# A change to a kernel

A Trainium2 kernel in Tile. Each change is traced through the code before it is run; then its result is given, and at the end why.

## The inputs

From the reference program:

~~~python
D_MODEL = 1024
BATCH = 1
SEQ = 1024
DEPTH = 1
A_HEADS = 8
A_KV_HEADS = 2
A_HEAD_DIM = 64
IDX_HEADS = 8
IDX_DIM = 64
TOPK_MAX = 256
B_HEADS = 8
B_HEAD_DIM = 64
A_WIDTH = A_HEADS * A_HEAD_DIM
B_WIDTH = B_HEADS * B_HEAD_DIM
MIX_WIDTH = A_WIDTH + B_WIDTH
A_KV_WIDTH = A_KV_HEADS * A_HEAD_DIM
IDX_Q_WIDTH = IDX_HEADS * IDX_DIM
IN_SPLITS = (A_WIDTH, A_KV_WIDTH, A_KV_WIDTH, IDX_Q_WIDTH, IDX_DIM, IDX_HEADS,
             B_WIDTH, B_WIDTH, B_WIDTH, B_HEADS)
IN_COLS = sum(IN_SPLITS)
Q_BLOCK = 128
N_GROUPS = 4
EXPERTS_PER_GROUP = 8
N_EXPERTS = N_GROUPS * EXPERTS_PER_GROUP
TOPK_EXPERT = 2
D_FF_EXPERT = D_MODEL // 4
N_MOD = 6
EPS = 1e-6
kernel_name = 'hymba_dsa_fox_hmoe_adaln_block'
_drawn_inputs = setup_inputs
def setup_inputs(seed: int = 0) -> dict:
    key = jax.random.key(seed)
    ks = jax.random.split(key, 20)
    f32 = jnp.float32
    nrm = lambda k, shape, s: jax.random.normal(k, shape, f32) * s
    return {
        'x': nrm(ks[0], (BATCH, SEQ, D_MODEL), 1.0),
        'c': nrm(ks[1], (BATCH, D_MODEL), 1.0),
        'w_ada': nrm(ks[2], (DEPTH, D_MODEL, N_MOD * D_MODEL), 0.5 * D_MODEL ** -0.5),
        'b_ada': nrm(ks[3], (DEPTH, N_MOD * D_MODEL), 0.01),
        'g_mix': 1.0 + nrm(ks[4], (DEPTH, D_MODEL), 0.01),
        'w_in': nrm(ks[5], (DEPTH, D_MODEL, IN_COLS), D_MODEL ** -0.5),
        'b_forget': jax.random.uniform(ks[6], (DEPTH, B_HEADS), f32, 1.0, 4.0),
        'g_out_a': 1.0 + nrm(ks[7], (DEPTH, A_WIDTH), 0.01),
        'g_out_b': 1.0 + nrm(ks[8], (DEPTH, B_WIDTH), 0.01),
        'w_out': nrm(ks[9], (DEPTH, MIX_WIDTH, D_MODEL), MIX_WIDTH ** -0.5),
        'g_ffn': 1.0 + nrm(ks[10], (DEPTH, D_MODEL), 0.01),
        'w_group': nrm(ks[11], (DEPTH, D_MODEL, N_GROUPS), D_MODEL ** -0.5),
        'b_group': nrm(ks[12], (DEPTH, N_GROUPS), 0.01),
        'w_router': nrm(ks[13], (DEPTH, N_GROUPS, D_MODEL, EXPERTS_PER_GROUP), D_MODEL ** -0.5),
        'b_router': nrm(ks[14], (DEPTH, N_GROUPS, EXPERTS_PER_GROUP), 0.01),
        'w_gate': nrm(ks[15], (DEPTH, N_EXPERTS, D_MODEL, D_FF_EXPERT), D_MODEL ** -0.5),
        'w_up': nrm(ks[16], (DEPTH, N_EXPERTS, D_MODEL, D_FF_EXPERT), D_MODEL ** -0.5),
        'w_down': nrm(ks[17], (DEPTH, N_EXPERTS, D_FF_EXPERT, D_MODEL), D_FF_EXPERT ** -0.5),
        'g_final': 1.0 + nrm(ks[18], (D_MODEL,), 0.01),
    }
def setup_inputs(seed=0):
    import zlib
    import numpy as np
    out = dict(_drawn_inputs(seed))
    spreads = {}
    factors = {'g_mix': 3.462,
     'g_out_a': 8.0,
     'g_out_b': 8.0,
     'g_ffn': 7.948,
     'b_group': 8.0,
     'b_router': 8.0,
     'g_final': 5.816}
    for name, (base, spread) in spreads.items():
        noise = np.random.default_rng([zlib.crc32(name.encode()), seed]).standard_normal(out[name].shape)
        drawn = base * np.exp(spread * noise) if base else spread * noise
        out[name] = __import__('jax').numpy.asarray(drawn.astype(out[name].dtype))
    for name, factor in factors.items():
        out[name] = (out[name] * factor).astype(out[name].dtype)
    return out
~~~

## The kernel

This version passes the check below. Parts that the changes do not touch are left out, as marked.

~~~python
from contextlib import ExitStack
import concourse.bass as bass
import concourse.tile as tile
from concourse import mybir
from concourse._compat import with_exitstack
from concourse.masks import make_identity
F32 = mybir.dt.float32
F32R = mybir.dt.float32r
BF = mybir.dt.bfloat16
I32 = mybir.dt.int32
U16 = mybir.dt.uint16
AF = mybir.ActivationFunctionType
OP = mybir.AluOpType
AX = mybir.AxisListType
D = 1024
L = 1024
NT = 8
NK = 8
WIN = 2896
C_AQ, C_AK, C_AV, C_IQ, C_IK, C_IW, C_BQ, C_BK, C_BV, C_BF = (
# ... lines 21 to 25 left out
NE = 32
FF = 256
FAR = 4096
def dap(t, off, ap):
    return bass.AP(tensor=t.tensor, offset=t.offset + off, ap=ap)
@with_exitstack
def hymba_block(ctx: ExitStack, tc: tile.TileContext, x, c, w_ada, b_ada, g_mix, w_in, b_forget,
                g_out_a, g_out_b, w_out, g_ffn, w_group, b_group, w_router, b_router, w_gate, w_up,
                w_down, g_final, out, dbg=None, stop=None):
    nc = tc.nc
    V, S, G, T, Q = nc.vector, nc.scalar, nc.gpsimd, nc.tensor, nc.sync
    dbg = dbg or {}
    const = ctx.enter_context(tc.tile_pool(name="const", bufs=1))
    upool = ctx.enter_context(tc.tile_pool(name="u", bufs=1))
# ... lines 40 to 48 stand in the diff
        return i
    at = {}
    ko = tc.keep_in_program_order
    def paced(i):
        return after(i, at["pace"]) if "pace" in at else i
    def mm(*a, **k):
        i = tc.keep_in_program_order(T.matmul(*a, **k))
        at["pe"] = i
        return i
    def tr(*a):
        i = tc.keep_in_program_order(T.transpose(*a))
        at["pe"] = i
        return i
    def half(name, dt=F32, shape=(128, 512)):
        return small.tile(list(shape), dt, name=name, tag="half", bufs=3)
    def ps1(name, shape=(128, 512), dt=F32):
        return psum.tile(list(shape), dt, name=name, tag="p", bufs=4)
    def ps2(name, shape=(128, 1024), dt=F32):
        return psum.tile(list(shape), dt, name=name, tag="m", bufs=2)
    def sm(name, shape, dt=F32, bufs=2):
        return small.tile(list(shape), dt, name=name, tag=name, bufs=bufs)
# ... lines 70 to 76 stand in the diff
        load_x(i)
    identf = const.tile([128, 128], F32, name="identf")
    make_identity(nc, identf)
    identb = const.tile([128, 128], BF, name="identb")
    V.tensor_copy(identb, identf)
    ones = const.tile([128, 128], F32, name="ones")
# ... lines 83 to 85 left out
    G.affine_select(diag, diag, pattern=[[-1, 128]], compare_op=OP.is_ge, fill=-BIG, base=0,
                    channel_multiplier=1)
    diagT = const.tile([128, 128], BF, name="diagT")
    V.memset(diagT, 0.0)
    G.affine_select(diagT, diagT, pattern=[[1, 128]], compare_op=OP.is_ge, fill=-BIG, base=0,
                    channel_multiplier=-1)
    ct = const.tile([128, 8], F32, name="ct")
    Q.dma_start(ct, dap(c, 0, [[8, 128], [1, 8]]))
    vt = const.tile([32, 128], F32, name="vt")
    Q.dma_start(vt[0:8], dap(g_mix, 0, [[128, 8], [1, 128]]))
    Q.dma_start(vt[8:12], dap(g_out_a, 0, [[128, 4], [1, 128]]))
    Q.dma_start(vt[12:16], dap(g_out_b, 0, [[128, 4], [1, 128]]))
    Q.dma_start(vt[16:24], dap(g_ffn, 0, [[128, 8], [1, 128]]))
    Q.dma_start(vt[24:32], dap(g_final, 0, [[128, 8], [1, 128]]))
    bfg = const.tile([128, 1], F32, name="bfg")
    Q.dma_start(bfg[96:104], dap(b_forget, 0, [[1, 8], [1, 1]]))
    bt = half("bt", shape=(16, 128))
    Q.dma_start(bt, dap(b_ada, 0, [[128, 16], [1, 128]]))
# ... lines 104 to 109 left out
        V.tensor_scalar(v, ssq, inv, EPS, op0=OP.mult, op1=OP.add)
        V.tensor_scalar(b, v.bitcast(I32), 1, None, op0=OP.logical_shift_right)
# ... lines 112 to 120 left out
    def ada_load(sec, rows=range(8)):
        ws = []
        for j in rows:
            w = u("wada")
            Q.dma_start(w, dap(w_ada, j * 6144 + sec * 1024, [[8 * 6144, 128], [1, 1024]]))
            ws.append(w)
        return ws
    def split(raw, name, shape=(128, 1024), eng=None, pin=False):
        hi = u(name + "h", F32R, shape)
        lo = u(name + "l", F32R, shape)
        two = S.activation(hi, raw, AF.Copy), (eng or V).tensor_sub(lo, raw, hi.bitcast(F32))
# ... lines 132 to 134 left out
        return hi, lo
# ... lines 136 to 149 left out
        ko(S.activation(xt[i], xt[i], AF.Copy, scale=rs[:, i:i + 1]))
# ... lines 151 to 166 left out
    S.activation(cs, ct, AF.Exp, scale=-1.0)
    V.tensor_scalar(cs, cs, 1.0, None, op0=OP.add)
# ... lines 169 to 191 left out
    for j in range(8):
        for q in range(4 if j == 7 else 1):
            sl = slice(q * 256, (q + 1) * 256) if j == 7 else slice(0, 1024)
# ... lines 195 to 208 left out
    for k in range(NK):
        hi, lo, t = u(f"hh{k}", F32R), u(f"hl{k}", F32R), u("ht")
        ko(S.activation(hi, xT[k], AF.Identity, scale=A[:, k:k + 1], bias=Sh[:, k:k + 1]))
        ko(V.tensor_scalar(t, xT[k], A[:, k:k + 1], Sh[:, k:k + 1], op0=OP.mult, op1=OP.add))
        shift(k + 2)
        ko((G if k in (1, 3, 5) else V).tensor_sub(lo, t, hi.bitcast(F32)))
# ... lines 215 to 220 left out
    PASSES = ((0, 0), (0, 1), (1, 0))
    def load_w(name, runs, pin=False):
        res = []
        for j in range(2):
            raw = u(name + "r", shape=(128, 4, 256))
# ... lines 226 to 248 left out
        for hf in range(2):
# ... lines 250 to 252 left out
    for hf in range(2):
        sl = slice(hf * 512, (hf + 1) * 512)
        p = pk[hf]
        S.activation(K1[0:64, sl], p[0:64], AF.Copy)
        S.activation(K1[64:128, sl], p[0:64], AF.Copy)
        V.tensor_sub(K2[0][0:64, sl], p[0:64], K1[0:64, sl].bitcast(F32))
        V.tensor_sub(K2[1][64:128, sl], p[0:64], K1[0:64, sl].bitcast(F32))
        S.activation(tz[64:128, sl], p[64:128], AF.Copy)
# ... lines 261 to 264 left out
    for i, t, o in ((7, k76, 0), (6, k76, 1024), (5, k543, 0), (4, k543, 768), (3, k543, 1408),
                    (2, half("k2", BF, (128, 1024)), 0)):
        key[i] = t[:, o:o + (i + 1) * 128]
    def index_group(g, w=None):
        w = w or load_w("wiq", [(C_IQ + g * 256, 256)])
        Q1 = {}
        for m in range(2):
# ... lines 272 to 274 left out
            for n0, n in ((256, 256), (512, 512)):
                p = proj_T(lambda k, a: w(k, a, slice(m * 128, (m + 1) * 128)), n0, n)
                sl = slice(n0, n0 + n)
                S.activation(Q1[e][0:64, sl], p[0:64, :n], AF.Copy)
                S.activation(Q1[o][64:128, sl], p[64:128, :n], AF.Copy)
                V.tensor_sub(Q1[e][64:128, sl], p[0:64, :n], Q1[e][0:64, sl].bitcast(F32))
                V.tensor_sub(Q1[o][0:64, sl], p[64:128, :n], Q1[o][64:128, sl].bitcast(F32))
        return Q1
    def index_scores(Q1, i):
        w_ = (i + 1) * 128
        if i not in score:
            if i == 2:
                both = u("score24")
                score[2], score[4] = both[:, 0:384], both[:, 384:1024]
            else:
                score[i] = u(f"score{i}", shape=(128, w_))
        for h in sorted(Q1):
# ... lines 292 to 303 left out
            else:
                last = V.scalar_tensor_tensor(score[i], r, wv, score[i], op0=OP.mult, op1=OP.add)
        if h == 7:
            ko(G.affine_select(score[i][:, i * 128:], score[i][:, i * 128:], pattern=[[-1, 128]],
                               compare_op=OP.is_ge, fill=NEG, base=0, channel_multiplier=1))
            S.activation(key[i], halves(i)[:, :, 1].bitcast(BF), AF.Copy)
            dump(f"score{i}", score[i])
        return last
    Q1 = index_group(0, wiq)
    iw = const.tile([128, 64], F32, name="iw")
    p = ps1("piw")
    for i in range(NT):
        T.transpose(p[:, i * 8:(i + 1) * 8], tz[64:72, i * 128:(i + 1) * 128], identf[64:72, 64:72])
# ... lines 317 to 324 stand in the diff
        return t
    def vblock(j, t):
        b = j * NT + t
        return VT[b // 5][:, b % 5]
    def v_load(g):
# ... lines 330 to 332 left out
        for k0 in range(0, NK, kk):
            raw = u("wvr", shape=(128, kk, ng))
            o = 0
            for c0, n in VG[g]:
                Q.dma_start(raw[:, :, o:o + n], dap(w_in, k0 * 128 * WIN + c0, [[WIN, 128], [128 * WIN, kk], [1, n]]))
                o += n
            parts.append(split(raw, "wv", (128, kk, ng), G, True))
        return kk, ng, parts
    def v_tile(g, wv, t, hook=None):
# ... lines 342 to 344 left out
        for k in range(NK):
            for a, b in PASSES:
                at["mm"] = T.matmul(p[:, :ng], hT[a][k][:, t * 128:(t + 1) * 128], parts[k // kk][b][:, k % kk, :],
# ... lines 348 to 351 left out
        for z in range(ng // 128):
            S.activation(vblock(2 * g + z, t).rearrange("p (h d) -> p h d", d=64)[:, 0:3:2],
                         p[:, z * 128:(z + 1) * 128].rearrange("p (h d) -> p h d", d=64), AF.Copy)
    VT = [vtile(j) for j in range(4)]
    w1 = load_w("wiq", [(C_IQ + 256, 256)])
# ... lines 357 to 359 left out
    todo = list(range(NT))
    for i in range(2, NT):
        index_scores(Q1, i)
        if i == 3:
            Q1b = index_group(1, w1)
        if i > 3 and todo:
            v_tile(0, wv0, todo.pop(0))
    for i in range(2, NT):
        mark = index_scores(Q1b, i)
        if i == WV1:
            wv1 = v_load(1)
        if todo:
            v_tile(0, wv0, todo.pop(0))
# ... lines 373 to 375 left out
    class Search:
        def __init__(self, tiles, signs):
            self.tiles, self.signs = tiles, signs
            n, z = len(tiles), tiles[0]
# ... lines 380 to 387 left out
        def tally(self, i, src, thr, op=OP.is_ge):
# ... lines 389 to 441 left out
        return next(f.col(f.bits.bitcast(F32), i) for f in finds if i in f.tiles)
# ... lines 443 to 458 left out
    def tick(n, mark=None):
# ... lines 460 to 477 left out
        v_tile(1, wv1, t, lambda: tick(1, at["mm"]))
# ... lines 479 to 482 left out
        V.tensor_scalar(tz[R], tz[R], bfg[R], None, op0=OP.add)
        V.scalar_tensor_tensor(a1[R], tz[R], -1.0, tz[R], op0=OP.mult, op1=OP.max)
        S.activation(a1[R], a1[R], AF.Exp, scale=-1.0)
        S.activation(a1[R], a1[R], AF.Ln, bias=1.0)
        V.scalar_tensor_tensor(z[R], tz[R], 0.0, a1[R], op0=OP.min, op1=OP.subtract)
# ... lines 488 to 493 left out
    def proj_pair(w, cols, name, scale, beside=None):
        d = dram.tile([2, 128, L], F32, name=name)
        hi, lo = u("pjh", F32R), u("pjl", F32R)
        for hf in range(2):
            sl = slice(hf * 512, (hf + 1) * 512)
# ... lines 499 to 519 left out
    def mask_row(i):
# ... lines 521 to 535 left out
        def both():
            paced(V.scalar_tensor_tensor(st["gt"], st["gt"], -1.0, st["eq"], op0=OP.add, op1=OP.add))
# ... lines 538 to 566 left out
    def cp(dst, src, q=None):
# ... lines 568 to 581 left out
    def max_steps(n):
# ... lines 583 to 585 left out
        def rows(i):
# ... lines 587 to 591 left out
            for n0 in range(0, w_, 512):
                m = min(512, w_ - n0)
                last = n0 + m == w_
# ... lines 595 to 639 left out
    def value_steps(n, P):
# ... lines 641 to 643 left out
        cols = slice(0, 128) if par == 0 else slice(64, 192)
        po = {}
        def step(hf, kb):
# ... lines 647 to 653 left out
            mm(po[hf][:, q0 - hf * 512:], vblock(blk, kb)[:, cols], pt, start=(kb == 0), stop=(kb == 4 * hf + 3))
            if kb == 4 * hf + 3:
                S.activation(DEN[g, z][row, hf * 512:(hf + 1) * 512], po[hf][OTHER[par]], AF.Copy)
                S.activation(otile(g, hf, z)[row], po[hf][MAIN[par]], AF.Copy)
        return [((hf + 1) * 512 - max(kb * 128, hf * 512), lambda hf=hf, kb=kb: step(hf, kb))
                for hf in range(2) for kb in range(4 * hf + 4)]
    def normalise(g, z):
# ... lines 661 to 668 left out
        def two():
            paced(V.scalar_tensor_tensor(st["r"], den, 2.0, st["r"], op0=OP.subtract, op1=OP.mult))
# ... lines 671 to 675 left out
    OH = {}
    ssq4 = const.tile([128, 2, 4, 8], F32, name="ssq4")
    def norm_steps(g, z, more=None):
        sq = []
        def squares():
            sq.append(u("osq", shape=(128, 2, 512)))
# ... lines 682 to 685 left out
        def sums():
            p = ps1("psqc")
            for i in range(NT):
                mm(p[:, i:i + 1], sq[0][:, i // 4, (i % 4) * 128:(i % 4 + 1) * 128], ones[:, 0:1], start=True, stop=True)
# ... lines 690 to 692 left out
    def group_norm(g):
        t = sm("ssqt", [128, 8])
        if g:
            t = ssq4[:, g, 3]
        else:
            V.tensor_reduce(t, ssq4[:, g, 1:4].rearrange("p z i -> p i z"), AX.X, OP.add)
# ... lines 699 to 705 stand in the diff
    held = {}
    def prep(n):
        j, par = (n % 8) // 2, n % 2
        e = E0[par]
        if n < 8:
            h = 2 * j + par
# ... lines 712 to 718 left out
        else:
# ... lines 720 to 724 left out
            sl = held["sl"]
            fill_q(par, QA[j])
            cp(qx[par][e + 2:e + 3], sl[h:h + 1], G)
            cp(qx[par][e + 3:e + 4], sl[32 + h:33 + h], G)
            fill_cross(par, QA[j], KA if n < 10 else None)
    def positions():
        pos = u("pos", F32R)
        ip = u("ip", I32)
        paced(G.iota(ip, pattern=[[1, 1024]], base=0, channel_multiplier=0))
        V.tensor_copy(pos, ip)
        sl, isl = u("sl", F32R), u("isl", I32)
        G.iota(isl[0:8, :], pattern=[[0, 1024]], base=126 << 23, channel_multiplier=-(1 << 23))
        V.tensor_copy(sl[0:8], isl[0:8].bitcast(F32))
        V.scalar_tensor_tensor(sl[32:40], pos[0:8].bitcast(F32), -1.0, isl[0:8].bitcast(F32),
                               op0=OP.mult, op1=OP.mult)
        held["pos"], held["sl"] = pos, sl
    def merge(streams, extra=()):
        todo = []
        for k, ((lo, hi), steps) in enumerate(streams):
            tot = sum(c for c, _ in steps) or 1.0
            t = 0.0
            for c, f in steps:
                todo.append((lo + (hi - lo) * (t + 0.5 * c) / tot, k, f))
                t += c
        todo += [(t, len(streams), f) for t, f in extra]
        for _, _, f in sorted(todo, key=lambda z: z[:2]):
            at["pace"] = at["pe"]
            f()
    late = {}
    wo = {}
    def out_weights(g, j):
        raw = u("wor")
        paced(Q.dma_start(raw, dap(w_out, (g * 512 + j * 128) * D, [[D, 128], [1, D]])))
        V.scalar_tensor_tensor(raw, raw, gcol[:, 8 + g * 4 + j:9 + g * 4 + j], late["gm"], op0=OP.mult, op1=OP.mult)
        wo[g, j] = split(raw, "wo", eng=V if g else G)
    wr = const.tile([128, 8, 36], F32, name="wr")
    br = const.tile([128, 36], F32, name="br")
    def router_weights():
        p = ps1("plc")
        sfb = u("sfb", shape=(128, 8, 128))
        V.tensor_copy(sfb, late["sfc"][:, :, None].to_broadcast([128, 8, 128]))
# ... lines 766 to 825 left out
    def ada_steps(sec, name):
# ... lines 827 to 835 left out
        def finish():
# ... lines 837 to 842 left out
            if name in ("sf", "af"):
# ... lines 844 to 851 left out
                late[name + "c"] = col
        return [lambda j=j: add(j) for j in range(8)], finish
    g2s, w = wb
    KA = proj_pair(lambda k, a, sl: g2s[a][:, k, sl], slice(0, 128), "KA", 1.0)
    for m in range(4):
        if m == 2:
            rows, finish = max_steps(0)
            rows = [f for _, f in rows]
            beside = [rows[0:3], rows[3:5]]
        elif m == 3:
            beside = [rows[5:7], [rows[7], finish]]
        else:
            beside = None
        QA[m] = proj_pair(w, slice(m % 2 * 128, (m % 2 + 1) * 128), f"QA{m}", 0.125, beside)
        if m == 0:
            w1 = load_aq(1)
        if m == 1:
            w = w1
# ... lines 870 to 874 left out
    at["pace"] = at["pe"] = at["mm"]
    after(S.preload_act_table_set("natural_log_exp_and_others"), at["mm"])
    if True:
# ... lines 878 to 880 left out
        for n in range(17):
            streams = []
            if n < 16:
                PP[n] = {}
                streams.append(((0.07, 0.65) if n else (0.25, 0.85), score_steps(n, PP[n])))
            if n:
                streams.append(((0, 1), value_steps(n - 1, PP[n - 1])))
            if n + 1 < 16:
                rows, finish = max_steps(n + 1)
                streams.append(((0.15, 0.65) if n else (0, 0.5), rows))
            extra = side(n)
            if n + 1 < 16:
                extra.append((0.75, finish))
            if n + 2 < 16:
                extra.append((0.79 if n else 0.9, lambda n=n: prep(n + 2)))
            if norm:
                extra += zip(NW if n < 16 else (0.1, 0.2, 0.25, 0.3, 0.35), normalise(*norm.pop()))
            merge(streams, extra)
            if n and n <= 8 and (n - 1) % 2:
                norm.append((1, (n - 1) // 2))
            if n - 1 in (10, 11, 14, 15):
                norm.append((0, {10: 0, 11: 2, 14: 1, 15: 3}[n - 1]))
        for f in normalise(*norm.pop()):
            f()
    sf, af, gf = (late[k] for k in ("sf", "af", "gf"))
    bro = u("bro")
    after(Q.dma_start(bro, dap(g_ffn, 0, [[0, 128], [1, D]])), at["pe"])
    V.scalar_tensor_tensor(af, af, 1.0, bro, op0=OP.add, op1=OP.mult)
    h2d = dram.tile([L, D], F32, name="h2d")
    x2d = dram.tile([L, D], F32, name="x2d")
    lg4 = const.tile([128, NT, 4], F32, name="lg4")
    lg32 = const.tile([128, NT, 32], F32, name="lg32")
# ... lines 913 to 919 stand in the diff
        both = ps2("pout2") if g and i < 2 else None
        for hf in range(2):
            sl = slice(hf * 512, (hf + 1) * 512)
            p = ps1("pout") if both is None else both[:, sl]
            n = 0
            for z in range(4):
                hl = OH[g, th, z // 2]
                for a, b in PASSES:
                    at["out", i] = mm(p, hl[a][:, z % 2, io:io + 128], wo[g, z][b][:, sl], start=(n == 0), stop=(n == 11))
# ... lines 929 to 931 left out
            if both is None:
                V.scalar_tensor_tensor(xi[:, sl], p, ro[:, g, i:i + 1], xi[:, sl], op0=OP.mult, op1=OP.add)
        if both is not None:
            V.scalar_tensor_tensor(xi, both, ro[:, g, i:i + 1], xi, op0=OP.mult, op1=OP.add)
        at["pace"] = at["pe"]
    fixed = {}
    def fix(name, dt=F32R, shape=(128, 1024)):
        if name not in fixed:
            fixed[name] = u(name, dt, shape)
        return fixed[name]
# ... lines 942 to 944 left out
    def ffn_tile(i):
        xi = x2[i]
        h2t, h2p, sq = fix(f"h2t{i % 2}", F32), fix(f"y{i % 2}", F32, (128, 8, 128)), sm("sq1", [128, 1])
        S.activation(h2p, xi.rearrange("q (k p) -> q k p", k=8), AF.Square, accum_out=sq)
        G.tensor_mul(h2t, xi, af)
        rsqrt(r2s[:, i:i + 1], sq, 1, 1.0 / D)
# ... lines 951 to 954 left out
        else:
            S.activation(h2t, h2t, AF.Copy, scale=r2s[:, i:i + 1])
            G.tensor_tensor(h2q, a, b, op=OP.add)
        def put():
            Q.dma_start(h2d[i * 128:(i + 1) * 128], h2p.rearrange("q k p -> q (k p)"))
            Q.dma_start(x2d[i * 128:(i + 1) * 128], xi)
        return put
    def turn(i):
        p = ps2("ph2")
        for k in range(NK):
            tr(p[:, k * 128:(k + 1) * 128], x2[i][:, k * 128:(k + 1) * 128], identf)
        HT[i] = fix(f"xg{i % 2}", F32)
        S.activation(HT[i], p, AF.Copy)
    def logits(i):
        xT = HT[i]
        p = ps1("plg")
        for k in range(NK):
            mm(p[:, 0:36], xT[:, k * 128:(k + 1) * 128], wr[:, k], start=(k == 0), stop=(k == NK - 1))
        V.scalar_tensor_tensor(lg4[:, i], p[:, 0:4], r2s[:, i:i + 1], br[:, 0:4], op0=OP.mult, op1=OP.add)
        V.scalar_tensor_tensor(lg32[:, i], p[:, 4:36], r2s[:, i:i + 1], br[:, 4:36], op0=OP.mult, op1=OP.add)
    def const_iota(name, pattern, cm, base=0):
# ... lines 976 to 978 left out
        ti = half("ioi", I32, (128, n))
        G.iota(ti, pattern=pattern, base=base, channel_multiplier=cm)
# ... lines 981 to 987 left out
    G.affine_select(tri, tri, pattern=[[1, 128]], compare_op=OP.is_gt, fill=0.0, base=0, channel_multiplier=-1)
# ... lines 989 to 997 left out
    slot = const.tile([128, NT, 2], I32, name="slot")
# ... lines 999 to 1002 left out
    oh = mjunk.bitcast(F32).rearrange("p (t c e) -> p t c e", t=NT, c=2)
# ... lines 1004 to 1040 left out
        yield V.tensor_tensor(r4, r4, bc(b, 4), op=OP.is_lt)
# ... lines 1042 to 1052 left out
    def weigh(i0, n, B):
        s = slice(i0, i0 + n)
        ge, pg = sm("ge", [128, n, 4], bufs=1), sm("pg", [128, n], bufs=1)
# ... lines 1056 to 1062 left out
        def pair():
            yield V.tensor_tensor(d, m12[:, s, 1], m12[:, s, 0], op=OP.subtract)
# ... lines 1065 to 1068 left out
            yield V.tensor_tensor(val[:, s, 0, 1], e1, pg, op=OP.mult)
            yield V.tensor_tensor(val[:, s, 1, 1], val[:, s, 0, 1], d, op=OP.mult)
            for c_ in range(2):
                yield V.tensor_tensor(B[:, :, c_], oh[:, s, c_][:, :, :, None].to_broadcast([128, n, 32, 2]),
                                      val[:, s, c_][:, :, None, :].to_broadcast([128, n, 32, 2]), op=OP.mult)
        return group(), pair()
    def count_pairs(i0, n):
        p = ps1("pcnt", (128, n, 32))
        for i in range(i0, i0 + n):
            mm(p[:, i - i0], tri, ohs[:, i], start=True, stop=(i == 0))
            for j in range(i):
                mm(p[:, i - i0], onesb, ohs[:, j], start=False, stop=(j == i - 1))
        return p
    def place(i0, n, p, A):
        todo = [(i, c_) for i in range(n) for c_ in range(2)]
        for i, c_ in todo:
            yield V.tensor_tensor_reduce(sm("q", [128, 32]), oh[:, i0 + i, c_], p[:, i], 1.0, 0.0, OP.mult, OP.add,
# ... lines 1086 to 1088 left out
    def tables(n):
        if n > 1:
            a, b = (fix(f"raw{RING - k}", F32) for k in (2, 1))
        else:
            t = half("AB")
# ... lines 1094 to 1096 left out
    def run(*gens, pin=False):
        gens = list(gens)
        while gens:
            for g in list(gens):
                try:
                    i = next(g)
# ... lines 1103 to 1111 left out
    def enter(i0, A, B, tiles):
        if i0 + tiles[0] == 0:
            at["tab"] = ps1("ptab", (128, NE, 2))
        for i in tiles:
            for c_ in range(2):
                mm(at["tab"], A[:, i, c_], B[:, i, c_], start=(i0 + i + c_ == 0), stop=(i0 + i + c_ == NT))
        if i0 + tiles[-1] == NT - 1:
            V.tensor_scalar(tab, at["tab"][:, :, 0], float(FAR), None, op0=OP.add)
            V.tensor_copy(tabf, at["tab"][:, :, 1])
    def entries():
        e_ = half("eslot", shape=(128, NT, 2, 32))
        sl_ = sm("sl", [128, NT, 2], bufs=1)
        ko(V.tensor_tensor(e_, oh, eidx[:, None, None, :].to_broadcast([128, NT, 2, 32]), op=OP.mult))
# ... lines 1125 to 1147 stand in the diff
    SP1 = 6
    puts, LATER, LAST = [], 7, (0, 0, 6)
    for i in range(NT):
        out_part(i, 1)
        if i == 1:
            squares3()
# ... lines 1154 to 1158 left out
        if i == 4:
            for jj in range(2):
                group_split(0, 0, jj)
        if i == SP1:
            for jj in range(2):
                group_split(0, 1, jj)
        load_tiles(LOADS.get(i - 8, 0), at["out", i])
    for i in range(NT):
        out_part(i, 0, (lambda: turn(i - 1)) if i else None)
        puts.append(ffn_tile(i))
        if i < LATER:
            puts.pop(0)()
        load_tiles(LOADS.get(i, 0), at["out", i])
# ... lines 1172 to 1185 left out
    load_tiles(LAST[0], at["out", 7])
    for f in puts:
        f()
    load_tiles(RING - 2 - LAST[0] - sum(LOADS.values()), at["out", 7])
# ... lines 1190 to 1195 left out
    load_tiles(LAST[1], at["out", 7])
# ... lines 1197 to 1201 left out
    enter(6, A1, B1, (0,))
    group7, pair7 = weigh(7, 1, B2)
    run(then7, pair7, group7, pin=True)
    p = count_pairs(7, 1)
    run(place(7, 1, p, A2), pin=True)
    enter(7, A2, B2, (0,))
# ... lines 1208 to 1229 stand in the diff
        for k in range(NK):
            tr(p[:, k * 128:(k + 1) * 128], xg[:, k * 128:(k + 1) * 128], identf)
    def tokens(e):
        if e not in XS:
            tokens_T(e)
        p = XS[e]
        xh, xl = fix("xh"), fix("xl")
        ko(S.activation(xh, p, AF.Copy))
        ko(V.tensor_sub(xl, p, xh.bitcast(F32)))
        XS[e] = xh, xl
    def gate_up(e):
        xs, gu = XS.pop(e), GU.pop(e)
        pg = ps1("pgu")
# ... lines 1243 to 1249 stand in the diff
        pg = PG.pop(e)
        sg = half("sg", shape=(128, 256))
        ko(S.activation(sg, pg[:, 0:256], AF.Silu))
        AV[e] = half("at", shape=(128, 2, 128))
        ko(V.scalar_tensor_tensor(AV[e].rearrange("q k p -> q p k"), pg[:, 256:512].rearrange("q (p k) -> q p k", k=2),
                                  tabf[:, e:e + 1], sg.rearrange("q (p k) -> q p k", k=2),
                                  op0=OP.mult, op1=OP.mult))
    def act_T(e):
        av = AV.pop(e)
        p = ps1("pat")
        for k in range(2):
            tr(p[:, k * 128:(k + 1) * 128], av[:, k], identf)
# ... lines 1262 to 1281 stand in the diff
        return G.indirect_dma_start(out=x2d, out_offset=bass.IndirectOffsetOnAxis(ap=at_, axis=0),
                                    in_=y, in_offset=None, bounds_check=L - 1, oob_is_err=False, compute_op=OP.add)
# ... lines 1284 to 1310 stand in the diff
        for i in range(EARLY):
            ko(V.tensor_scalar(ow[:, i * 128:(i + 1) * 128], places, tn[:, i + 1:i + 2], None, op0=OP.is_equal))
        tn = tn[:, 0:1]
        for j, (name, op) in enumerate((("late", OP.is_lt), ("early", OP.is_ge))):
            ko(V.tensor_scalar(fn[:, j:j + 1], tn, EARLY * 128 - 0.5, float(FAR), op0=op, op1=OP.mult))
            ko(V.tensor_tensor(fn[:, j:j + 1], fn[:, j:j + 1], tn, op=OP.add))
            OW[name] = sm(name, [128, 1], I32, bufs=1)
            ko(V.tensor_copy(OW[name], fn[:, j:j + 1]))
    mxi = const.tile([128, 1], I32, name="mxi")
    tot = const.tile([128, NE], F32, name="tot")
    def totals():
        mxf = const.tile([128, 1], F32, name="mxf")
        p = ps1("ptot")
        for i in range(NT):
            mm(p[:, 0:NE], onesb, ohs[:, i], start=(i == 0), stop=(i == NT - 1))
        ko(V.tensor_copy(tot, p[:, 0:NE]))
        ko(V.tensor_reduce(mxf, tot, AX.X, OP.max))
        ko(V.tensor_copy(mxi, mxf))
# ... lines 1329 to 1335 stand in the diff
        XL[i] = Q.dma_start(X2[i], x2d[i * 128:(i + 1) * 128])
    def add_last(i):
        e = NE - 1
        p = ps2("pf")
        for hf in range(2):
            sl = slice(hf * 512, (hf + 1) * 512)
            for a in range(2):
                mm(p[:, sl], OW[e][:, i * 128:(i + 1) * 128], YS[e][a][:, sl], start=(a == 0), stop=(a == 1))
        ko(V.tensor_tensor(X2[i], X2[i], p, op=OP.add))
        square(i)
    def square(i, pool=None):
        O[i] = u("of")
        ko(S.activation(O[i], X2[i], AF.Square, accum_out=sqf[:, i:i + 1]))
        if i in (POOL if pool is None else pool):
            ko(G.tensor_mul(O[i], X2[i], bfin))
    def mean(i, n):
        ko(V.tensor_scalar(vf[:, i:i + n], sqf[:, i:i + n], 1.0 / D, EPS, op0=OP.mult, op1=OP.add))
# ... lines 1353 to 1356 left out
        ko(V.tensor_tensor(a, v, y, op=OP.mult))
        ko(V.scalar_tensor_tensor(a, a, -0.5, y, op0=OP.mult, op1=OP.mult))
        ko(V.scalar_tensor_tensor(y, a, 1.5, y, op0=OP.add, op1=OP.mult))
    POOL = (0, 2, 4)
    def last_norm(i, pool=POOL):
        if i in pool:
            ko(S.activation(O[i], O[i], AF.Copy, scale=yf[:, i:i + 1]))
        else:
            ko(V.scalar_tensor_tensor(O[i], X2[i], yf[:, i:i + 1], bfin, op0=OP.mult, op1=OP.mult))
        Q.dma_start(dap(out, i * 128 * D, [[D, 128], [1, D]]), O[i])
    for j in range(4):
        split_gu(0, j)
# ... lines 1369 to 1424 stand in the diff
                p = ps1("pbf")
                for k in range(4):
# ... lines 1427 to 1441 stand in the diff
        fetch(i)
    add_last(0)
    add_last(1)
    mean(0, 1)
    add_last(2)
# ... lines 1447 to 1470 left out
    with tc.If(most > 128):
# ... lines 1472 to 1474 left out
        Q.dma_start(tab2d.rearrange("(a b) c -> a (b c)", b=NO), far)
# ... lines 1476 to 1479 left out
        V.tensor_scalar(ext, tot, 128.5, None, op0=OP.is_ge)
# ... lines 1481 to 1483 left out
        V.tensor_tensor(base, end, ext, op=OP.subtract)
# ... lines 1485 to 1496 left out
        bs, of = fv(6)[:, 0:16], fv(7)[:, 0:16]
        V.tensor_reduce(bs, w3, AX.X, OP.add)
        V.scalar_tensor_tensor(of, bs, -1.0, kf, op0=OP.add, op1=OP.add)
        V.scalar_tensor_tensor(of, of, 128.0, pf, op0=OP.mult, op1=OP.add)
        V.tensor_scalar(kf, kf, 0.5, float(FAR), op0=OP.is_lt, op1=OP.mult)
        V.tensor_tensor(of, of, kf, op=OP.add)
# ... lines 1503 to 1520 left out
        V.tensor_tensor(w4, w4, w5, op=OP.mult)
# ... lines 1522 to 1526 left out
        rows = u("ovri", I32, (128, 2, 16))
# ... lines 1528 to 1534 left out
        px, py = ps2("pxt"), ps2("py")
        pg, pa = ps1("pgu"), ps1("pat")
# ... lines 1537 to 1582 left out
def kernel(**inputs):
# ... lines 1584 to 1590 left out
    for name in _INS:
        a = _np.ascontiguousarray(inputs[name])
        arrays[f"in_{name}_dram"] = a
        args.append(nc.dram_tensor(f"in_{name}_dram", a.shape, _mybir.dt.from_np(a.dtype), kind="ExternalInput").ap())
    for i, (shape, dtype) in enumerate(_OUTS):
        dt = _mybir.dt.from_np(_np.dtype(dtype))
        args.append(nc.dram_tensor(f"out_{i}_dram", shape, dt, kind="ExternalOutput").ap())
# ... lines 1598 to 1602 left out
~~~

## The check

Each version is built for the chip and then run in the instruction-level simulator with its race detector on. The run must end, and the outputs must be finite and agree with the reference within bounds. A version can fail by a data race, a semaphore race, a deadlock, NaN or inf, wrong values, a read of memory that it has not written, or a refusal by the build. The simulator fills memory that was never written with NaN and refuses most reads of bytes that still belong to an earlier tile. Tile gives a tile its slot at its first write; tiles of one tag take their slots in the order in which the code first writes them, while other ready work may be reordered; a deadlock over slots is found when the kernel is built.

## Change 1, to the kernel above

~~~diff
--- before.py
+++ after.py
@@ -40,9 +40,11 @@
     small = ctx.enter_context(tc.tile_pool(name="small", bufs=1))
     psum = ctx.enter_context(tc.tile_pool(name="psum", bufs=1, space=bass.MemoryType.PSUM))
     dram = ctx.enter_context(tc.tile_pool(name="dram", bufs=1, space=bass.MemoryType.DRAM))
-    NU = 47
+    NU = 39
     def u(name, dt=F32, shape=(128, 1024)):
         return upool.tile(list(shape), dt, name=name, tag="u", bufs=NU)
+    def wide(name, dt=F32, shape=(128, 2, 1024)):
+        return upool.tile(list(shape), dt, name=name, tag="w", bufs=4)
     def after(i, dep):
         tc.add_manual_dep(i.ins, dep.ins.name, mybir.DependencyInfo(
             mybir.DependencyClass.NoSync, mybir.DependencyReason.DATA), reason="order")
@@ -70,7 +72,7 @@
     def dump(name, ap):
         if name in dbg:
             Q.dma_start(dbg[name], ap)
-    xt = [u(f"x{i}") for i in range(NT)]
+    xt = [t[:, i] for t in [wide(f"x{i}") for i in range(NT // 2)] for i in range(2)]
     def load_x(i):
         Q.dma_start(xt[i], dap(x, i * 128 * D, [[D, 128], [1, D]]))
     for i in range(NT):
@@ -317,8 +319,11 @@
     V.tensor_copy(iw, p[:, 0:64])
     dump("iw", iw)
     VG = [(C_AV, 128), (C_BV, 128)], [(C_BV + 128, 384)]
+    V8 = {}
     def vtile(j, mark=None):
-        t = u(f"VT{j}", shape=(128, 5, 192))
+        if j % 2 == 0:
+            V8[j // 2] = wide(f"VT{j}", shape=(128, 2, 5, 192))
+        t = V8[j // 2][:, j % 2]
         m = G.memset(t[:, :, 64:128], 1.0)
         if mark is not None:
             after(m, mark)
@@ -699,7 +704,11 @@
         rsqrt(ro[:, g], t, 8, 1.0 / 512)
     def group_split(g, hf, jj):
         t = O[g, hf, jj]
-        hi, lo = u("oh", F32R, (128, 2, 512)), u("ol", F32R, (128, 2, 512))
+        if g and (hf, jj) != (1, 1):
+            hl = wide("ohl", F32R, (128, 2, 2, 512))
+            hi, lo = hl[:, 0], hl[:, 1]
+        else:
+            hi, lo = u("oh", F32R, (128, 2, 512)), u("ol", F32R, (128, 2, 512))
         paced(S.activation(hi, t, AF.Copy))
         V.tensor_sub(lo, t, hi.bitcast(F32))
         OH[g, hf, jj] = hi, lo
@@ -913,7 +922,11 @@
     x2 = []
     def out_part(i, g, mid=None):
         if g:
-            x2.append(u("x2"))
+            if i < 2:
+                at["x2"] = at.get("x2") or wide("x2")
+                x2.append(at["x2"][:, i])
+            else:
+                x2.append(u("x2"))
             paced(Q.dma_start(x2[i], dap(x, i * 128 * D, [[D, 128], [1, D]])))
         xi = x2[i]
         th, io = i // 4, (i % 4) * 128
@@ -1125,23 +1138,25 @@
         ko(V.tensor_reduce(sl_, e_, AX.X, OP.add))
         ko(V.scalar_tensor_tensor(slot, pos, 32.0, sl_, op0=OP.mult, op1=OP.add))
         ko(V.tensor_copy(entf[:, :, :, 2], val[:, :, :, 1]))
-    RING = 28
-    raw = {e: ([], []) for e in range(NE)}
-    tiles = iter([(e, j) for e in range(NE) for j in range(6)])
+    RING = 29
+    raw = {e: {} for e in range(NE)}
+    order = [(e, j) for e in range(2) for j in range(4)]
+    for e in range(1, NE + 1):
+        order += [(e - 1, 4)] + [(e + 1, j) for j in range(4) if e + 1 < NE] + [(e - 1, 5)]
+    tiles = iter(enumerate(order))
     LOADS = {-5: 4, -1: 6, 2: 4, 3: 6, 4: 0, 5: 0, 6: 4}
     def load_tiles(n, mark):
         for _ in range(n):
-            e, j = next(tiles, (NE, 0))
+            k, (e, j) = next(tiles, (0, (NE, 0)))
             if e == NE:
                 return
-            t = fix(f"raw{(6 * e + j) % RING}", F32)
+            t = fix(f"raw{k % RING}", F32)
             if j < 4:
-                t = t.rearrange("p (z f c) -> p z f c", z=2, f=2)
-                for z, src in enumerate((w_gate, w_up)):
-                    after(Q.dma_start(t[:, z], dap(src, e * D * FF + j * 2 * FF, [[8 * FF, 128], [FF, 2], [1, FF]])), mark)
+                src = dap((w_gate, w_up)[j % 2], e * D * FF + j // 2 * 4 * FF, [[8 * FF, 128], [1, 4 * FF]])
             else:
-                after(Q.dma_start(t, dap(w_down, e * D * FF + (j - 4) * D, [[2 * D, 128], [1, D]])), mark)
-            raw[e][j // 4].append(t)
+                src = dap(w_down, e * D * FF + (j - 4) * D, [[2 * D, 128], [1, D]])
+            after(Q.dma_start(t, src), mark)
+            raw[e][j] = t
     squares, sums = norm_steps(0, 1)
     squares()
     squares3, sums3 = norm_steps(0, 3)
@@ -1208,22 +1223,27 @@
     xgs = [fix("xg0"), fix("xg1")]
     for t in xgs:
         G.memset(t, 0.0)
-    def split_tile(w, name, shape=(128, 1024), new=fix):
-        hi, lo = new(name + "h", F32R, shape), new(name + "l", F32R, shape)
-        ko(S.activation(hi, w, AF.Copy))
-        ko(V.tensor_tensor(lo, w, hi.bitcast(F32), op=OP.subtract))
-        return hi, lo
     XG, XS, AS, GU, DN, AV, PG, PY = [{} for _ in range(8)]
     def gather(e):
         XG[e] = xgs[e % 2]
         return ko(G.indirect_dma_start(out=XG[e], out_offset=None, in_=h2d,
                                        in_offset=bass.IndirectOffsetOnAxis(ap=tab[:, e:e + 1], axis=0),
                                        bounds_check=L - 1, oob_is_err=False))
+    def both(hi, lo, w):
+        ko(S.activation(hi, w, AF.Copy))
+        ko(V.tensor_tensor(lo, w, hi.bitcast(F32), op=OP.subtract))
+    def fix8(name):
+        if name not in fixed:
+            fixed[name] = wide(name, F32R, (128, 4, 2, 256))
+        return fixed[name]
     def split_gu(e, j):
-        GU.setdefault(e, []).append(split_tile(raw[e][0][j], f"wgu{j}", (128, 2, 2, 256)))
-    def split_dn(e, *js):
-        for j in js or range(2):
-            DN.setdefault(e, []).append(split_tile(raw[e][1][j], f"wd{j}", new=fix if e < NE - 1 else u))
+        hi, lo = fix8(f"wgu{j // 2}h"), fix8(f"wgu{j // 2}l")
+        both(hi[:, :, j % 2], lo[:, :, j % 2], raw[e][j].rearrange("p (f c) -> p f c", f=4))
+        GU[e] = [[fix8(f"wgu{k}{n}") for n in "hl"] for k in range(2)]
+    def split_dn(e):
+        hi, lo = fix("wd0h"), fix("wd0l")
+        both(hi, lo, raw[e][4])
+        DN[e] = hi, lo, raw[e][5]
     def tokens_T(e):
         xg = XG.pop(e)
         p = XS[e] = ps2("pxt")
@@ -1243,7 +1263,7 @@
         n = 0
         for k in range(NK):
             for a, b in PASSES:
-                at["gu"] = mm(pg, xs[a][:, k * 128:(k + 1) * 128], gu[k // 2][b][:, :, k % 2], start=(n == 0), stop=(n == 23))
+                at["gu"] = mm(pg, xs[a][:, k * 128:(k + 1) * 128], gu[k // 4][b][:, k % 4], start=(n == 0), stop=(n == 23))
                 n += 1
         PG[e] = pg
     def act(e):
@@ -1262,20 +1282,20 @@
         AS[e] = p
     def act_split(e):
         p = AS[e]
-        hl = half("ahl", F32R, (128, 2, 256))
-        ko(S.activation(hl[:, 0], p[:, 0:256], AF.Copy))
-        ko(V.tensor_sub(hl[:, 1], p[:, 0:256], hl[:, 0].bitcast(F32)))
-        AS[e] = hl
+        hl, af = half("ahl", F32R, (128, 2, 128)), fix("af", F32, (128, 2, 128))[:, e % 2]
+        ko(S.activation(hl[:, 0], p[:, 0:128], AF.Copy))
+        ko(V.tensor_sub(hl[:, 1], p[:, 0:128], hl[:, 0].bitcast(F32)))
+        ko(S.activation(af, p[:, 128:256], AF.Copy))
+        AS[e] = hl, af
     def down_proj(e):
-        hl, wd = AS.pop(e), DN.pop(e)
+        hl, af = AS.pop(e)
+        *wd, w1 = DN.pop(e)
         p = PY[e] = ps2("py")
         for hf in range(2):
-            n = 0
-            for k in range(2):
-                for a, b in PASSES:
-                    mm(p[:, hf * 512:(hf + 1) * 512], hl[:, a, k * 128:(k + 1) * 128],
-                       wd[k][b][:, hf * 512:(hf + 1) * 512], start=(n == 0), stop=(n == 5))
-                    n += 1
+            sl = slice(hf * 512, (hf + 1) * 512)
+            for n, (a, b) in enumerate(PASSES):
+                mm(p[:, sl], hl[:, a], wd[b][:, sl], start=(n == 0), stop=False)
+            mm(p[:, sl], af, w1[:, sl], start=False, stop=True)
     def scatter(e, at_=None):
         y = fix(f"y{e % 2}").rearrange("q k p -> q (k p)")
         at_ = tab[:, e:e + 1] if at_ is None else at_
@@ -1284,27 +1304,22 @@
     def store(e):
         p = PY.pop(e)
         y = fix(f"y{e % 2}").rearrange("q k p -> q (k p)")
-        if e < NE - 3:
-            ko(S.activation(y, p, AF.Copy))
-            ko(G.tensor_mul(y, y, gf))
+        ko(V.tensor_tensor(y, p, gf, op=OP.mult))
+        if e < NE - 1:
             ko(scatter(e))
         else:
-            ko(V.tensor_tensor(y, p, gf, op=OP.mult))
-            if e < NE - 1:
-                ko(scatter(e))
-            else:
-                d = ko(scatter(e, OW["late"]))
-                for i in range(EARLY):
-                    tc.declare_no_dep(d.ins, XL[i].ins, reason="rows of later tiles")
-                yh, yl = u("yh", F32R), u("yl", F32R)
-                for hf in range(2):
-                    sl = slice(hf * 512, (hf + 1) * 512)
-                    ko(S.activation(yh[:, sl], y[:, sl], AF.Copy))
-                    ko(V.tensor_sub(yl[:, sl], y[:, sl], yh[:, sl].bitcast(F32)))
-                YS[e] = yh, yl
+            d = ko(scatter(e, OW["late"]))
+            for i in range(EARLY):
+                tc.declare_no_dep(d.ins, XL[i].ins, reason="rows of later tiles")
+            yh, yl = u("yh", F32R), u("yl", F32R)
+            for hf in range(2):
+                sl = slice(hf * 512, (hf + 1) * 512)
+                ko(S.activation(yh[:, sl], y[:, sl], AF.Copy))
+                ko(V.tensor_sub(yl[:, sl], y[:, sl], yh[:, sl].bitcast(F32)))
+            YS[e] = yh, yl
     def where(e):
         tn, fn = sm("tn", [128, EARLY + 1], bufs=1), sm("fn", [128, 2], bufs=1)
-        ow = OW[e] = half("ow", F32R, (128, EARLY * 128))
+        ow = OW[e] = u("ow", F32R, (128, EARLY * 128))
         ko(V.tensor_copy(tn[:, 0:1], tab[:, e:e + 1]))
         for i in range(EARLY):
             ko(V.tensor_scalar(tn[:, i + 1:i + 2], tn[:, 0:1], -128.0 * i, None, op0=OP.add))
@@ -1329,7 +1344,6 @@
         entries()
     YS, OW, X2, XL, O = [{} for _ in range(5)]
     EARLY = 4
-    LATE = NE - 18
     sqf, vf, yf, nf = (const.tile([128, NT], F32, name=n) for n in ("sqf", "vf", "yf", "nf"))
     def fetch(i):
         X2[i] = u("xf")
@@ -1369,56 +1383,40 @@
     gather(0)
     load_tiles(LAST[2], gather(1))
     tokens(0)
-    for e in range(LATE):
+    for e in range(NE):
+        last = e == NE - 1
         if e:
             act_split(e - 1)
         if e > 1:
             store(e - 2)
-        gather(e + 2)
-        if e > 1:
+        if e + 2 < NE:
+            gather(e + 2)
+        if e:
             split_dn(e - 1)
             load_tiles(6, at["gu"])
-        gate_up(e)
-        if e == 0:
-            split_dn(0)
-            load_tiles(2, at["gu"])
-        for j in range(3):
-            split_gu(e + 1, j)
-        act(e)
-        tokens(e + 1)
-        split_gu(e + 1, 3)
-        if e:
-            down_proj(e - 1)
-        act_T(e)
-        if e == 0:
-            load_tiles(4, at["gu"])
-    act_split(LATE - 1)
-    store(LATE - 2)
-    split_dn(LATE - 1)
-    down_proj(LATE - 1)
-    for e in range(LATE, NE):
-        if e + 2 < NE:
-            gather(e + 2)
+        if e == NE - 10:
+            totals()
         if e == NE - 3:
             where(NE - 1)
+        if last:
+            down_proj(e - 1)
         gate_up(e)
-        load_tiles(6, at["gu"])
-        if e < NE - 1:
+        if not e:
+            load_tiles(6, at["gu"])
+        if not last:
+            for j in range(3):
+                split_gu(e + 1, j)
+        else:
             store(e - 1)
-        split_dn(e, 0)
+            for i in range(EARLY):
+                fetch(i)
+            split_dn(e)
         act(e)
-        split_dn(e, 1)
-        if e < NE - 1:
-            tokens_T(e + 1)
-        act_T(e)
-        act_split(e)
-        if e < NE - 1:
+        if not last:
             tokens(e + 1)
-            for j in range(2):
-                split_gu(e + 1, j)
-            if e < NE - 2:
-                split_gu(e + 1, 2)
-                split_gu(e + 1, 3)
+            split_gu(e + 1, 3)
+            if e:
+                down_proj(e - 1)
         else:
             bfin = u("bfin")
             for hf in range(2):
@@ -1427,15 +1425,9 @@
                     i = 24 + hf * 4 + k
                     mm(p[:, k * 128:(k + 1) * 128], identf[0:32, i:i + 1].to_broadcast([32, 128]), vt, start=True, stop=True)
                 ko(S.activation(bfin[:, hf * 512:(hf + 1) * 512], p, AF.Copy))
-            for i in range(EARLY):
-                fetch(i)
-        down_proj(e)
-        if e == NE - 10:
-            totals()
-        if e == NE - 2:
-            store(e)
-            split_gu(e + 1, 2)
-            split_gu(e + 1, 3)
+        act_T(e)
+    act_split(NE - 1)
+    down_proj(NE - 1)
     store(NE - 1)
     at["root"] = ko(S.preload_act_table_set("sqrt_and_others"))
     for i in range(EARLY, NT):
~~~

### Trace

1. Hunks, in order.
- `NU = 39` and new `wide`: tag "u" falls from 47 to 39 slots, tag "w" gets 4 slots of 2048 fp32.
- `xt`: 4 wide tiles, two views each.
- `vtile`: one wide tile per pair j, held in `V8`.
- `group_split`: three of the g = 1 tiles become wide "ohl".
- `out_part`: x2[0] and x2[1] share one wide tile.
- `RING = 29`, `raw` as dicts, a new `order`, new load shapes (one DMA per tile).
- `both`, `fix8`, `split_gu`, `split_dn`: wgu tiles become 4 wide tiles; one wd pair remains.
- `gate_up`: index `gu[k // 4][b][:, k % 4]`.
- `act_split`, `down_proj`: second contraction half in plain F32, new fixed tile "af".
- `store`: VectorE path for all experts; `ow` moves from "half" to "u".
- `LATE` removed; one expert loop with moved loads, splits and `totals`.

2. Space. Before: 47 × 4096 = 192512 bytes per partition. After: 39 × 4096 + 4 × 8192 = 159744 + 32768 = 192512. No growth; `ow` moves into an existing slot.

3. Do the four wide slots suffice in order? The x tiles take 4. Forty blocks of V (`b // 5` with five groups of `NT`) make eight vtiles, so 4 wide tiles holding blocks 0–9, 10–19, 20–29 and 30–39. Group A uses blocks 0–7; `VG` puts the B columns in the blocks from 8 on. If B's heads are the first eight steps, as `norm.append((1, ...))` for n ≤ 8 indicates, tiles 1–3 free before the g = 1 splits, which ask for exactly three. Tile 0 frees after the A heads and x2 takes it. The wgu tiles come after `out_part` and `ffn_tile` finish with ohl and x2. The call sites of `group_split(1, ...)` are left out; nothing printed contradicts the order.

4. Are the "u" slots enough in the expert loop? Fixed: raw 29, xg 2, y 2, xh and xl 2, wd0h and wd0l 2, af 1, total 38, plus `gf` makes 39. It fits exactly. `ow`, xf, bfin, yh and yl come near the end, when ring tiles have had their last access and are released. No cycle is visible.

5. Is the new weight layout consistent? A load reads `e * D * FF + j // 2 * 4 * FF` with `[[8 * FF, 128], [1, 4 * FF]]`: partition p gets rows 8p + 4(j//2) to 8p + 4(j//2) + 3, of gate for even j and up for odd j. `split_gu` writes `hi[:, :, j % 2]` of tile `wgu{j // 2}h`, shape (128, 4, 2, 256). `gate_up` takes `[:, k % 4]` of tile k // 4, giving 2 × 256 = 512 columns with gate first, the order `act` expects. One PSUM bank holds it. Consistent.

6. Is the mixed accumulation legal? `down_proj` issues three F32R matmuls with `start` at n = 0 and then `mm(p[:, sl], af, w1[:, sl], start=False, stop=True)`. `af` and `w1` are both F32 in SBUF, and `logits` already multiplies F32 tiles. Each 512-column half is one bank, so by the Trainium skill's PSUM page the one starting matmul clears its own bank only, and the later ones add. `af` is written by `act_split` for slot e % 2 before its reader. It closes.

7. Ring positions. `order` has (0,0..3) at 0–3 and (1,0..3) at 4–7. The loop then gives (0,4) at 8, (2,0..3) at 9–12, (0,5) at 13, (1,4) at 14, and so on. In general (e,4) is at 8 + 6e for e ≤ 30, and (e,j) for e ≥ 2 at 6e − 3 + j. The slot is k % 29.

8. How many tiles are loaded before the loop? `LOADS` sums to 4 + 6 + 4 + 6 + 0 + 0 + 4 = 24; the first loop uses keys −5 and −1, the second the rest. `LAST` is (0, 0, 6). The middle call loads 29 − 2 − 0 − 24 = 3, so 27, leaving raw27 and raw28 to `tables`. Then `load_tiles(LAST[2], gather(1))` brings 6 more: positions 27–32, in slots 27, 28, 0, 1, 2, 3. Slots 0–3 held (0,0..3), which `split_gu(0, j)` has read just above. Total 33.

9. Is that count real, or is a load hidden? Test it on the passing version. RING 28 gives 26 + 6 = 32. At e = 0, `split_dn(0)` precedes `load_tiles(2)`: positions 32 and 33, slots 4 and 5, which held (0,4) and (0,5), just read. After all gate and up splits of expert 1, `load_tiles(4)` fills slots 6–9, which held (1,0..3). At e = 2, 38–43 go to slots 10–15: (1,4), (1,5), (2,0..3), all read by then. The count fits tightly, so it stands.

10. New e = 0. The lines are `gate_up(e)`, then `if not e: load_tiles(6, at["gu"])`, and only then `for j in range(3): split_gu(e + 1, j)`. The six loads are positions 33–38, slots 33 % 29 = 4 to 38 % 29 = 9. Those slots hold (1,0), (1,1), (1,2), (1,3), (0,4) and (2,0). Has any been read? Only `split_gu(0, ...)` has run. None has.

11. What then is read? Position 33 is 8 + 6·4 + 1, the first gate tile of expert 6; 34–36 are (6,1..3), 37 is (4,5), 38 is (5,4). `fix` returns the same tile object, so `raw[1][0]` and `raw[6][0]` are one tile. Tile tracks dependencies in program order: the later `split_gu(1, 0)` waits for the DMA of (6,0). Expert 1 therefore runs with expert 6's gate and up weights, and `split_dn(0)` at e = 1 reads slot 8, now (4,5) rather than (0,4).

12. Does it right itself? At e = 1, positions 39–44 go to slots 10–15, which hold (2,1..3), (0,5), (1,4) and (3,0). `split_gu(2, ...)` and `down_proj(0)`, which reads `raw[0][5]`, come later. The safe number loaded after trip e is 29 + (6e + 3) = 6e + 32, since positions up to 6e + 2 have been read; the code has 39 + 6e. It is seven too far on every steady trip, such as e = 15, until the order ends.

13. At the end 192 tiles are exhausted and `load_tiles` returns early, so no KeyError follows. The last experts may keep their own weights; the middle ones do not.

14. Could this show up otherwise? The overwritten bytes are whole, finite weights, ordered by Tile's own waits, so no race, NaN or stale-tile read follows. The ring tiles are never re-slotted, so no slot wait arises. The overflow block's body is largely left out and is not judged.

15. Forecast: the version builds and runs to the end, but nearly every expert multiplies with other experts' weights. This is fixed by program order and so certain on every schedule. The outputs are finite and wrong.

Verdict before the run: it gives wrong values (chance of passing: 4 in 100).

### Result

The version deadlocked.

~~~text
DeadlockException: Deadlock detected!
Tile h2t1_5982 (needed by I-5986, InstTensorTensor from kernel.py::962) is waiting for a slot of tag 'u' of pool 'u' (bufs=39); all of that tag's slots are held by af_5077, gf_5410, h2t0_5918, oh_5772, oh_5776, oh_5840, oh_5844, ol_5773, ol_5777, ol_5841, ol_5845, raw0_5734, raw1_5736, raw2_5738, raw3_5740, raw4_5878, raw5_5880, raw6_5882, raw7_5884, raw8_5886, raw9_5888, sf_4731, woh_5495, woh_5507, woh_5515, woh_5524, wol_5496, wol_5508, wol_5516, wol_5525, x2_5636, x2_5676, x2_5742, x2_5780, x2_5810, x2_5848, xg0_5965, y0_5919, y1_5983.
If the tiles on a line above must be live at the same time, raise bufs= for their tag or give some of them another tag.
  line 1590, in kernel: with _tile.TileContext(nc) as tc:
~~~

## Trying a fix

`h2t1` of `ffn_tile(1)` finds all 39 "u" slots held: `sf`, `af`, `gf`; six `x2`; eight `oh`/`ol` of g = 0; eight `woh`/`wol`; `raw0` to `raw9`; `h2t0`, `y0`, `y1`, `xg0`. `xg1`, first written by `turn(1)`, makes the demand 41, and none of these ends before trip 3's `out_part`. `NU = 39` set it off: moving `x2[0]` and `x2[1]` to "w" saves two slots, while three idle "ohl" tiles cannot serve "u". At most eight ring tiles may precede trip 2; `LOADS` brings ten. Shifting loads later keeps tags and tiles. Step 4 counted only the expert loop. Steps 10 to 13 rightly found a second fault, ring loads running seven ahead: six at e = 0 and one in `LAST[2]` must go.

~~~diff
--- before.py
+++ after.py
@@ -1145,5 +1145,5 @@
         order += [(e - 1, 4)] + [(e + 1, j) for j in range(4) if e + 1 < NE] + [(e - 1, 5)]
     tiles = iter(enumerate(order))
-    LOADS = {-5: 4, -1: 6, 2: 4, 3: 6, 4: 0, 5: 0, 6: 4}
+    LOADS = {-5: 4, -1: 4, 2: 0, 3: 4, 4: 0, 5: 0, 6: 4}
     def load_tiles(n, mark):
         for _ in range(n):
@@ -1162,5 +1162,5 @@
     squares3, sums3 = norm_steps(0, 3)
     SP1 = 6
-    puts, LATER, LAST = [], 7, (0, 0, 6)
+    puts, LATER, LAST = [], 7, (0, 0, 5)
     for i in range(NT):
         out_part(i, 1)
@@ -1402,6 +1402,4 @@
             down_proj(e - 1)
         gate_up(e)
-        if not e:
-            load_tiles(6, at["gu"])
         if not last:
             for j in range(3):
~~~

Eight ring tiles make trip 2's demand 39. After trip 3 it is 26 + 12 = 38. The later call then brings 11, still 27 in all. `LAST[2]` makes 32, and each trip from e = 1 reaches 6e + 32, the limit of step 12. The expert loop needs exactly 39, so a "u" tile in a left-out line, likely in the overflow block, is the main risk. Chance of passing: 77 in 100.

The patched version passed the check.

The run confirms that fewer early ring loads remove the slot deadlock; the patched version was not run on a chip. The patch cures the fault and keeps 39 "u" and 4 "w" slots. It gives up some early loading: 16 tiles instead of 24 before the later call, and 32 instead of 39 by the end of e = 0. No run tested the `LOADS` and ring edits apart. Raising `NU` could also mend the slot count, if SBUF has room for more slots, which the printed lines do not settle; it would not touch the ring overrun.

## Why change 1 failed

The rule, from the code and the message, is that a tag's slots serve only that tag. The deaths of "ohl" and of x2[0] and x2[1] therefore give nothing to "u". Before the change `NU = 47` protected these lines: with all eight x2 tiles in "u", the same count gives at most 43 at `turn(1)`, and the loads after trips 2 and 3 bring it to 45 and 46.

The ring has a second rule: a load into a `fix` tile has to follow the last read of what the tile held. Tile orders accesses but cannot tell whose weights are meant. Before the change each refill followed those reads.

On a chip. The build stops while the instructions are being ordered, so no program exists and nothing reaches a chip.

On a chip. The build stops while the instructions are being ordered, so no program exists and nothing reaches a chip.

The trace in hindsight. Step 2 compared only bytes: "192512 bytes per partition … No growth". Equal bytes in two tags are not interchangeable slots. Step 3 checked the order inside "w" alone. Step 4 counted "u" only in the expert loop and concluded "No cycle is visible"; no step counted the `ffn_tile` loop, where "u" is also crowded. The printed `LOADS`, `x2.append(u("x2"))` and `fix` calls allowed that count.

Step 14's "no slot wait arises" looked only at the ring tiles, yet ten of them are among the holders that keep `h2t1` waiting. Step 15's "builds and runs to the end" is therefore false, and with it the forecast and the verdict of wrong values, since the failing version gave no outputs.

The ring overrun of steps 10 to 12 recounts correctly, but the failing version never ran that far, because the build stopped first. The patched version drops the load at e = 0 and one load of `LAST[2]`, so its passing does not show the overrun in action.

To carry over. When a change moves slots from one tag to another at equal bytes, count the live tiles of each tag at every crowded phase, including what a tile's death no longer frees, not just the total bytes and the final loop.
